# A change to a kernel

A Trainium2 kernel in raw Bass. Each change is traced through the code before it is run; then its result is given, and at the end why.

## The inputs

From the reference program:

~~~python
D_MODEL = 1024
BATCH = 1
SEQ = 256
DEPTH = 2
CTX_LEN = 256
GRID_W = 64
MLA_HEADS = 8
MLA_NOPE = 64
MLA_ROPE = 32
MLA_V = 64
MLA_QK = MLA_NOPE + MLA_ROPE
Q_LORA = 768
KV_LORA = 256
NA_HEADS = 8
NA_DIM = 64
NA_KH = 8
NA_KW = 16
D_FF = 4 * D_MODEL
N_BRANCH = 2
ROPE_BASE = 10000.0
ROPE_PAIRS = MLA_ROPE // 4
EPS = 1e-6
Q_BLOCK = 128
OFF_CQ = N_BRANCH * D_MODEL
OFF_CKV = OFF_CQ + Q_LORA
OFF_KR = OFF_CKV + KV_LORA
OFF_NA = OFF_KR + MLA_ROPE
IN_COLS = OFF_NA + 3 * NA_HEADS * NA_DIM
N_MEM = 256
GROUP_WIDTH = 512
D_MIX = 4 * GROUP_WIDTH
NORM_EPS = 1e-6
RET_HEADS = 4
RET_HEAD_DIM = 128
RET_CHUNK = 128
SSD_HEADS = 8
SSD_HEAD_DIM = 64
SSD_GROUPS = 2
SSD_STATE = 128
SSD_CONV = 4
SSD_CHUNK = 128
SSD_BC = SSD_GROUPS * SSD_STATE
SSD_CONV_DIM = GROUP_WIDTH + 2 * SSD_BC
SSD_NORM_GROUP = GROUP_WIDTH // SSD_GROUPS
DT_MIN = 1e-3
DT_MAX = 1e-1
A_INIT_MIN = 1.0
A_INIT_MAX = 16.0
SB_HEADS = 4
SB_HEAD_DIM = 128
SB_BLOCK = 128
MEM_HEADS = 4
MEM_HEAD_DIM = 128
def setup_inputs(seed=0):
    out = dict(first_inputs(seed))
    for name, value in second_inputs(seed + 1).items():
        if name != "x":
            out[name + "_2"] = value
    return out
def setup_inputs(seed=0):
    import zlib
    import numpy as np
    out = dict(_drawn_inputs(seed))
    spreads = {}
    factors = {'g_qa': 8.0,
     'g_mla_q': 8.0,
     'g_mla_k': 8.0,
     'g_na_q': 8.0,
     'g_na_k': 8.0,
     'rpb': 8.0,
     'pre_norm_g_2': 2.781,
     'post_norm_g_2': 4.782,
     'conv_b_2': 4.294,
     'd_skip_2': 200.0,
     'ssd_norm_g_2': 18.338,
     'mem_norm_g_2': 8.0}
    for name, (base, spread) in spreads.items():
        noise = np.random.default_rng([zlib.crc32(name.encode()), seed]).standard_normal(out[name].shape)
        drawn = base * np.exp(spread * noise) if base else spread * noise
        out[name] = jnp.asarray(drawn.astype(out[name].dtype))
    for name, factor in factors.items():
        out[name] = (out[name] * factor).astype(out[name].dtype)
    return out
~~~

## The kernel

This version passes the check below. Parts that the changes do not touch are left out, as marked.

~~~python
from contextlib import ExitStack
import numpy as np
import concourse.bass as bass
from concourse import mybir
F32 = mybir.dt.float32
ALU = mybir.AluOpType
ACT = mybir.ActivationFunctionType
AXX = mybir.AxisListType.X
P = 128
D, L, T, TC = 1024, 2, 256, 256
KT = D // P
TT = T + TC
# ... lines 13 to 15 left out
FF = 4 * D
EPS = 1e-6
RING, SLOT = 5, 2048
BANKS = 8
W2 = 384
GRID, KW, KH = 64, 16, 8
NEG = -1e30
AHEAD = 3
# ... lines 24 to 29 stand in the diff
GROUP = 3
GT = 8
NG = FF // P // GT
SPLIT = ("g1", "mo", "no", "g2", "out", "ff1", "ff2")
F32R = mybir.dt.float32r
RAW = 3
SMALL, SMALL_RAW, SMALL_HI = 1024, 6, 4
PLAIN2 = ("memk", "memv", "row", "uk", "uv")
SPLIT2 = ("cq", "ckv", "kr", "nq", "nk", "nv", "uq", "dt", "xbc", "rq", "rk", "sq", "sk", "mq", "rv", "sv", "gate", "out2")
PROJ2 = ([t for i in range(4) for t in (("xbc", 2 * i), ("sq", i), ("xbc", 2 * i + 1), (("rv", "sv")[i // 2], i % 2))]
         + [t for i in range(4) for t in (("rq", i), ("sk", i))] + [("dt",)]
         + [t for i in range(4) for t in (("rk", i), ("mq", i))])
C_CQ, C_CKV, C_KR, C_NA = 2 * D, 2 * D + QL, 2 * D + QL + KVL, 2 * D + QL + KVL + ROPE
(O_RQ, O_RK, O_RV, O_RG, O_XBC, O_Z, O_DT, O_SQ, O_SK, O_SV, O_SG, O_MQ, O_MG, _) = np.cumsum(
# ... lines 44 to 130 left out
def weight_chunks():
    chunks, place = [], {}
    for e in weight_entries():
        size = e[4] * len(e[5])
# ... lines 135 to 141 left out
def ring_slots(chunks):
    out, small, held, big, pairs = [], {}, [], {}, {}
    for i, (entries, _) in enumerate(chunks):
        kd = kind(entries[0][0])
        new = not i or (kind(chunks[i - 1][0][0][0]) == 1) != (kd == 1)
        if new and kd == 1:
            big = {a: [small[b][1] for b in (2 * a, 2 * a + 1)] for a in range(RAW)}
            pairs = {0: held, 1: None}
            slot, pair = -1, 1
# ... lines 151 to 154 left out
        if kd == 1:
            slot, pair = (slot + 1) % RAW, 1 - pair
# ... lines 157 to 170 left out
def columns(sizes):
    at, out = 0, {}
# ... lines 173 to 185 left out
def program(nc, dram, numbers):
    chunks, place = weight_chunks()
    ctx = ExitStack()
    with ctx:
        def sb(name, shape):
            return ctx.enter_context(nc.sbuf_tensor(name, shape, F32))
# ... lines 192 to 197 left out
        def signal(name, *key, by=1):
            s = sem(name)
            count[name] += by
            assert (name, *key) not in seen, (name, *key)
            seen[(name, *key)] = count[name]
            return s, by
        def event(name, *key):
            assert not numbers or (name, *key) in numbers, (name, *key)
            return sem(name), numbers.get((name, *key), 1)
        def buffers(ring_name, items):
            rings[ring_name], turn[ring_name], freed[ring_name] = items, 0, [None] * len(items)
        def take(eng, ring_name, key, until):
            s = turn[ring_name] % len(rings[ring_name])
            turn[ring_name] += 1
            if freed[ring_name][s] is not None:
                eng.wait_ge(*event(*freed[ring_name][s]))
            freed[ring_name][s] = until
            seen[("slot", ring_name, key)] = s
            return rings[ring_name][s]
        def chunk_used(i):
            return numbers.get(("chunk_used", i), ("none",))
        def given(ring_name, key):
            return rings[ring_name][numbers.get(("slot", ring_name, key), 0)]
        def bank(key):
            return given("bank", key)
        buffers("bank", [ctx.enter_context(nc.psum_tensor(f"bank{i}", [P, 512], F32)) for i in range(BANKS)])
# ... lines 224 to 232 left out
        sq_all = sb("sq", [P, 4, TT])
# ... lines 234 to 237 left out
        tmp_all = sb("tmp", [P, 4, TT])
# ... lines 239 to 242 left out
        silc = sb("silc", [P, 3, 16])
# ... lines 244 to 252 left out
        c_rows = sb("c_rows", [P, 2, D])
        mod_sum = sb("mod_sum", [P, L, 2, 48])
# ... lines 255 to 281 left out
        def loaded(i):
            return f"small_in{slots[i][1]}" if slots[i][0] > 1 else f"weights_in{slots[i][1]}"
# ... lines 284 to 288 left out
        def p(name, l=None):
            a, b = PARAMS[name]
            n = (b - a) // L if l is not None else b - a
            return par[:, a + (l or 0) * n:a + (l or 0) * n + n]
        def mod(l, s):
            return mod_ctx[:, l, :] if s else p("b_ada", l)
        def c(name):
            return con[:, CONST[name][0]:CONST[name][1]]
        ident, ones, pair, eps, one = c("ident"), c("ones"), c("pair"), c("eps"), c("one")
        cq = lowrank[:, 0:3072].rearrange("p (k t) -> p k t", k=6)
# ... lines 299 to 305 left out
        product = probT[:, :, :, :].rearrange("p a k t -> p a (k t)")
        product1 = prob_all[:, :, :].rearrange("p (a b) t -> p a (b t)", a=2)
        rows1 = lowrank[:, :].rearrange("p (a k) -> p a k", a=2)
        ada = wide[:, :].rearrange("p (j k c) -> p j k c", j=FIRST, k=KT)
        c_diag = lowrank[:, 0:2 * D]
        c_flat = c_rows[:, :, :].rearrange("p s k -> p (s k)")
# ... lines 312 to 319 left out
        at = 2048 + 8 * T
# ... lines 321 to 367 left out
        block = ctx.enter_context(nc.Block())
        @block.tensor
        def _(pe):
            used = {"chunk": -1, "open": set()}
            def next_bank(*key, until):
                return take(pe, "bank", key, until)
            def weights(*key):
# ... lines 375 to 379 left out
                slot = (small if slots[i][0] > 1 else ring)[:, slots[i][1], :]
                return slot[:, off:off + nk * w].rearrange("p (k w) -> p k w", k=nk)
            def split_weights(key):
                i, off, nk, w = place[key]
                if i != used["chunk"]:
                    used["chunk"] = i
                    pe.wait_ge(*event("w_lo", i))
                used["open"].add(i)
                if slots[i][0] == 3:
                    both = small_hi[:, slots[i][3], :], small_lo[:, slots[i][1], :]
                else:
                    both = [w_parts[slots[i][3]][:, a, :] for a in range(2)]
                return [v[:, off:off + nk * w].rearrange("p (k w) -> p k w", k=nk) for v in both]
# ... lines 393 to 404 left out
            def full(ins, *key, more=False):
                ins.then_inc(*signal("psum_full", *key))
                for i in used["open"]:
                    seen[("chunk_used", i)] = ("psum_full", *key)
                if not more:
                    used["open"] = set()
# ... lines 411 to 422 left out
            def sum_squares(name, l, n, w, stationary=ones):
                ps = next_bank("ss", name, l, until=("rs_log", name, l))
                if n > 2:
                    pe.wait_ge(*event("square_used", name, l, n - 3))
                for k in range(max(0, n - 2), n):
                    if k == n - 1 or n <= 2:
                        pe.wait_ge(*event("squared", name, l, k))
                    mm = pe.matmul(ps[:, 0:w], stationary, given("sq", (name, l, k))[:, 0:w],
                                   start=k == max(0, n - 2), stop=k == n - 1)
                full(mm, "ss", name, l)
# ... lines 433 to 485 left out
            def softmax_attention(tiles, until="y_copied", between=None, beyond=None):
                for i in range(len(tiles) + AHEAD):
                    if i < len(tiles):
                        g, u, nk, score, _ = tiles[i]
# ... lines 490 to 495 left out
                    if i >= AHEAD:
                        g, u, nk, _, _ = tiles[i - AHEAD]
                        pe.wait_ge(*event("probs", g, u))
                        ps = next_bank(g, "T", u, until=("probT", g, u))
                        for k in range(nk):
                            mm = pe.transpose(ps[:, P * k:P * k + P], given("prob", (g, u))[:, P * k:P * k + P], ident)
# ... lines 502 to 504 left out
                one_value(tiles[-1], until)
            def one_value(tile, until):
                g, u, _, _, value = tile
                pe.wait_ge(*event("probT", g, u))
# ... lines 509 to 542 stand in the diff
                    if l and k == 6:
                        half_sum("n1", l, 1)
# ... lines 545 to 550 stand in the diff
                    ps = next_bank(name, l, i, until=(copied_by(name, l), name, l, i))
                    full(split_linear(ps[:, 0:TT - c0], (name, l, i), h_hi1[:, :, c0:TT], h_lo1[:, :, c0:TT], None),
                         name, l, i)
                def project_heads(name, c0, behind=None):
                    for i in range(5):
# ... lines 556 to 561 left out
                def project_keys(behind=None):
                    for k in range(KT):
                        pe.wait_ge(*event("h_lo", "n1", l, len(streams(l)) - KT + k))
# ... lines 565 to 709 left out
            for lw in range(L):
# ... lines 711 to 870 left out
                sum_squares("n4", l, KT, T)
                if lw + 1 < L:
                    memory_keys(l + 1, 1)
                    memory_keys(l + 1, 2)
                    memory_values(l + 1, 0, 0)
                    sum_squares("n3", l + 1, KT, T)
                    memory_values(l + 1, 0, 1)
        @block.sync
# ... lines 879 to 892 stand in the diff
                        sp.wait_ge(*event("w_lo", j))
# ... lines 894 to 901 stand in the diff
        @block.gpsimd
        def _(pool):
            for l in range(L):
                pool.wait_ge(*event("psum_full", "mq", l, NH - 1))
                pool.dma_start(bias[:, :, :, :], dram["bias"][l]).then_inc(*signal("bias_in", l, by=16))
                for b in range(ROWS, 48 if l == 0 else 0):
                    if b < ROWS + 2:
                        pool.wait_ge(*event("psum_full", ("na", l), "T", 2 * NH - 1))
                    else:
                        pool.wait_ge(*event("row_used", 0, b - 2))
                    pool.dma_start(prob_all[:, 2 * (b % 2):2 * (b % 2) + 2, :].rearrange("p a t -> p (a t)"),
                                   dram["rows0"][b - ROWS]).then_inc(*signal(f"rows0_in{b % 2}", b, by=16))
                for j in range(ADA if l == 0 else 0):
                    if j == 0:
                        pool.wait_ge(*event("psum_full", "out", l, KT - 1, 1))
                    if j > 1:
                        pool.wait_ge(*event("row_used", 1, 2 * j - 3))
                    pool.dma_start(rows1[:, j % 2, :], dram["rows"][j]).then_inc(*signal(f"rows1_in{j % 2}", j, by=16))
            pool.wait_ge(*event("row_used", 1, 47))
            pool.dma_start(mem, dram["mem"]).then_inc(*signal("mem_in", by=16))
            pool.wait_ge(*event("psum_full", "out", L - 1, KT - 1))
            pool.dma_start(con2, dram["con2"]).then_inc(*signal("con2_in", by=16))
        @block.scalar
        def _(act):
            def rms(name, l, n, rows, w, used):
                r = take(act, "rs", (name, l), used)[0:rows, 0:w]
                act.wait_ge(*event("psum_full", "ss", name, l))
                act.activation(r, bank(("ss", name, l))[0:rows, 0:w], ACT.Ln, bias=eps[0:rows, :], scale=1.0 / n).then_inc(*signal("rs_log", name, l))
                act.wait_ge(*event("rs_log", name, l))
                act.activation(r, r, ACT.Exp, scale=-0.5).then_inc(*signal("rs", name, l))
            def square(name, l, k, n, src, rows=slice(0, P), kr=False):
                until = ("square_used", name, l, k) if k < n - 2 else ("psum_full", "ss", name, l)
                if (name, l, k) in (("n2", 0, KT - 3), ("n1", 1, KT - 3)):
                    until = (*until, 1)
                s = take(act, "sq", (name, l, k), until)
                if kr:
                    act.wait_ge(*event("kr_squared", l))
                    act.activation(s[NOPE:QK, :], krope[NOPE:QK, 1, :], ACT.Copy)
                act.activation(s[rows, 0:src.shape[-1]], src, ACT.Square).then_inc(*signal("squared", name, l, k))
            def half_square(name, l, k, a, done):
                s = take(act, "sq", (name, l, k), ("psum_full", "ss", name, l, 1)) if a == 0 else given("sq", (name, l, k))
                act.wait_ge(*event(*done, k, a))
                act.activation(s[:, cut[a]], x[:, k, cut[a]], ACT.Square).then_inc(*signal("squared", name, l, k, a))
            def half_rms(name, l, a, used):
                r = (take(act, "rs", (name, l), used) if a == 0 else given("rs", (name, l)))[:, cut[a]]
                act.wait_ge(*event("psum_full", "ss", name, l, a))
                act.activation(r, bank(("ss", name, l, a))[:, 0:T], ACT.Ln, bias=eps, scale=1.0 / D).then_inc(*signal("rs_log", name, l, a))
                act.wait_ge(*event("rs_log", name, l, a))
# ... lines 950 to 957 left out
                        half_square(name, l, KT - 1, 1, done)
                    high(k)
                half_rms(name, l, 1, used)
            def copy_values(name, l, i, t, dst, src_key):
# ... lines 962 to 971 stand in the diff
                        g, v, w = tiles[i - AHEAD]
                        act.wait_ge(*event("psum_full", g, "T", v))
                        if i - AHEAD >= 4:
                            last, u, _ = tiles[i - AHEAD - 4]
                            act.wait_ge(*event("psum_full", last, "Y", u // 2))
                        act.activation(probT[:, (v // 2) % 2, 0:w // P, P * (v % 2):P * (v % 2) + P],
                                           bank((g, "T", v))[:, 0:w].rearrange("p (k q) -> p k q", q=P), ACT.Copy).then_inc(*signal("probT", g, v))
                    if i < len(tiles):
                        g, u, w = tiles[i]
                        e = take(act, "prob", (g, u), ("psum_full", g, "T", u))
                        act.wait_ge(*event("neg_max", g, u))
                        act.activation(e[:, 0:w], bank((g, "S", u))[:, 0:w], ACT.Exp, bias=stat[:, u % 4, 0:1],
                                           accum_out=stat[:, u % 4, 1:2]).then_inc(*signal("exp", g, u))
                        if between:
                            between(g, u)
            def logistic(e, before, name, *key):
                act.wait_ge(*event(before, *key))
# ... lines 989 to 993 left out
            def split_weights(key, ahead=2):
                for i in range(split_next["at"], split_end(key, ahead)):
                    kd, slot, _, pair, before = slots[i]
                    split_next["at"] = i + 1
                    if kd not in (1, 3):
                        continue
                    size = chunks[i][1]
                    act.wait_ge(*event(loaded(i), i))
                    for j in before or []:
                        act.wait_ge(*event(*chunk_used(j)))
                    if before is None:
                        act.wait_ge(*event("h_lo", "h", l_now[0], KT - 1))
                    if kd == 3:
                        act.activation(small_hi[:, pair, 0:size], small[:, slot, 0:size], ACT.Copy).then_inc(*signal("w_hi", i))
                        continue
                    act.activation(w_parts[pair][:, 0, 0:size], ring[:, slot, 0:size], ACT.Copy).then_inc(*signal("w_hi", i))
            def split_quarter(i, q):
                _, slot, _, pair, before = slots[i]
                cols = slice(SLOT // 4 * q, SLOT // 4 * q + SLOT // 4)
                if q == 0:
                    split_next["at"] = i + 1
                    act.wait_ge(*event(loaded(i), i))
# ... lines 1016 to 1019 left out
                ins = act.activation(w_parts[pair][:, 0, cols], ring[:, slot, cols], ACT.Copy)
                if q == 3:
                    ins.then_inc(*signal("w_hi", i))
            act.preload_act_table_set("natural_log_exp_and_others")
            act.wait_ge(*event("par_in"))
            act.activation(silc[:, 0, :], p("c"), ACT.Exp, scale=-1.0).then_inc(*signal("c_exp"))
            act.wait_ge(*event("con_in"))
            for l in range(L):
# ... lines 1028 to 1030 left out
                def high_n2(k, a):
                    act.wait_ge(*event("scaled", "n2", l, k, a))
                    if k == 0:
                        act.wait_ge(*event("psum_full", "out", l, KT - 1, a))
                    act.activation(h_parts[:, 0, k, cut[a]], given("raw", ("n2", l, k, a))[:, cut[a]], ACT.Identity,
                                   bias=mod(l, a)[:, 24 + k:25 + k]).then_inc(*signal("h_hi", "n2", l, k, a))
                def norm2():
                    rms("n2", l, D, P, cw, ("scaled", "n2", l, KT - 1))
                    for k in range(KT):
                        act.wait_ge(*event("scaled", "n2", l, k))
                        if k == 0:
                            act.wait_ge(*event("psum_full", "out", l, KT - 1))
                        r = given("raw", ("n2", l, k))
                        for s in ((1, 0) if t0 == 0 else (0,)):
                            cols = slice((1 - s) * TC, (1 - s) * TC + TC)
                            ins = act.activation(h_parts[:, 0, k, cols], r[:, cols], ACT.Identity,
# ... lines 1047 to 1060 stand in the diff
                        square("n1", l, k, KT, x[:, k, :])
                    split_weights(("cq", l, 3), 1)
                def high_h(j):
                    k, _, both = streams(l)[j]
                    if l and j < KT:
                        act.wait_ge(*event("scaled", "n1", l, j))
                        act.activation(h_hi1[:, k, cut[0]], given("raw", ("n1", l, k))[:, cut[0]], ACT.Identity,
                                       bias=mod(l, 0)[:, k:k + 1]).then_inc(*signal("h_hi", "n1", l, j))
                        return
                    act.wait_ge(*event("scaled", "n1", l, j))
                    for s in both:
                        cols = slice((1 - s) * TC, (1 - s) * TC + TC)
                        ins = act.activation(h_hi1[:, k, cols], h[:, k, cols], ACT.Identity, bias=mod(l, s)[:, k:k + 1])
                    ins.then_inc(*signal("h_hi", "n1", l, j))
# ... lines 1075 to 1086 stand in the diff
                    if l and name in ("cq", "nq"):
                        act.wait_ge(*event("psum_full", name, l, i))
                        square(*key, bank((name, l, i))[:, 0:TT - c0])
                        act.activation(heads1[name][:, i, c0:TT], bank((name, l, i))[:, 0:TT - c0],
                                       ACT.Copy).then_inc(*signal("copied1", name, l, i))
                    else:
                        act.wait_ge(*event("copied", name, l, i))
                        square(*key, heads1[name][:, i, c0:TT])
                def head_rms(name, i, c0):
                    rms((name, i), l, ND, P, TT - c0, ("normed", (name, i), l, 0))
                def high_cq(k):
                    act.wait_ge(*event("normed", "cq", l, k))
                    act.activation(cq_hi[k][:, t0:TT], cq[:, k, t0:TT], ACT.Copy).then_inc(*signal("cq_hi", l, k))
# ... lines 1100 to 1109 left out
                def projected_keys(behind=None):
# ... lines 1111 to 1116 left out
                    act.activation(krope[NOPE:QK, 1, :], krope[NOPE:QK, 0, :], ACT.Square).then_inc(*signal("kr_squared", l))
# ... lines 1118 to 1171 left out
                for i in range(2 * KT + 1):
# ... lines 1173 to 1181 left out
                    if i:
                        before = (("g1", "g2")[(i - 1) % 2], l, (i - 1) // 2)
# ... lines 1184 to 1376 left out
        def _(dve):
# ... lines 1378 to 1385 left out
            def add_square(name, l, k, w):
                s, before = (given("sq", (name, l, j))[:, 0:w] for j in (k, k - 1))
                dve.wait_ge(*event("squared", name, l, k))
                if k > 1:
                    dve.wait_ge(*event("square_used", name, l, k - 2))
                else:
                    dve.wait_ge(*event("squared", name, l, 0))
                dve.tensor_tensor(s, s, before, ALU.add).then_inc(*signal("square_used", name, l, k - 1))
# ... lines 1394 to 1399 left out
            def softmax(tiles, y_out, between=None):
                for i in range(len(tiles) + AHEAD + 3):
# ... lines 1402 to 1417 left out
                    if i >= AHEAD + 3 and tiles[i - AHEAD - 3][1] % 2 == 0:
                        g, u, _ = tiles[i - AHEAD - 3]
# ... lines 1420 to 1423 left out
            def split_weights(key, ahead=2):
                for i in range(split_next["at"], split_end(key, ahead)):
                    kd, slot, _, pair, _ = slots[i]
                    split_next["at"] = i + 1
                    if kd not in (1, 3):
                        continue
                    size = chunks[i][1]
                    dve.wait_ge(*event("w_hi", i))
                    if kd == 3:
                        dve.tensor_tensor(small_lo[:, slot, 0:size], small[:, slot, 0:size],
                                          small_hi[:, pair, 0:size].bitcast(F32), ALU.subtract).then_inc(*signal("w_lo", i))
                        continue
                    dve.tensor_tensor(w_parts[pair][:, 1, 0:size], ring[:, slot, 0:size],
                                      w_parts[pair][:, 0, 0:size].bitcast(F32), ALU.subtract).then_inc(*signal("w_lo", i))
            def split_quarter(i, q):
                _, slot, _, pair, _ = slots[i]
# ... lines 1440 to 1443 left out
                ins = dve.tensor_tensor(w_parts[pair][:, 1, cols], ring[:, slot, cols],
                                        w_parts[pair][:, 0, cols].bitcast(F32), ALU.subtract)
                if q == 3:
                    ins.then_inc(*signal("w_lo", i))
# ... lines 1448 to 1453 left out
            then(dve.tensor_scalar(silc[:, 1, :], silc[:, 0, :], 1.0, None, ALU.add))
            then(dve.reciprocal(silc[:, 0, :], silc[:, 1, :]))
            dve.tensor_tensor(silc[:, 2, :], silc[:, 0, :], p("c"), ALU.mult).then_inc(*signal("silu_c"))
            dve.wait_ge(*event("con_in"))
            dve.wait_ge(*event("silu_c"))
            for m in range(16):
                ins = dve.tensor_scalar(c_diag[:, P * m:P * m + P], ident, silc[:, 2, 2 * (m % KT) + m // KT:2 * (m % KT) + m // KT + 1],
                                        None, ALU.mult)
                if m % 4 == 3:
# ... lines 1463 to 1469 stand in the diff
                if l:
                    w = rows1[:, b // 2 % 2, D * (b % 2):D * (b % 2) + D]
                    dve.wait_ge(*event(f"rows1_in{b // 2 % 2}", b // 2))
                elif b >= ROWS:
                    w = prob_all[:, 2 * (b % 2):2 * (b % 2) + 2, :].rearrange("p a t -> p (a t)")
                    dve.wait_ge(*event(f"rows0_in{b % 2}", b))
                else:
                    i = place["row", l, b][0]
# ... lines 1478 to 1491 stand in the diff
                dve.tensor_tensor(mod(l, 1)[:, late], mod_sum[:, l, 1, late], p("b_ada", l)[:, late],
                                  ALU.add).then_inc(*signal("late_mod", l))
# ... lines 1494 to 1502 stand in the diff
                    ins = dve.tensor_tensor(mod(l, s)[:, 2 * j:2 * j + 2], a[:, :, s], p("b_ada", l)[:, 2 * j:2 * j + 2],
                                            ALU.add)
                ins.then_inc(*signal("mod", l, j))
            def memory_gain(l, k, where="memn_h"):
                dve.tensor_scalar(memn[where][:, k, :], mem[:, k, :], p("mem", l - L)[:, k:k + 1], None,
                                  ALU.mult).then_inc(*signal(where, l, k))
            for l in range(L):
                t0 = q0(l)
                cw = TT - t0
                def scale_h(j):
                    k, _, both = streams(l)[j]
                    if l and j < KT:
                        r = take(dve, "raw", ("n1", l, k), ("h_lo", "n1", l, k))
                        dve.scalar_tensor_tensor(r[:, cut[0]], x[:, k, cut[0]], amp[:, 0, k, 0:1], given("rs", ("n1", l))[:, cut[0]],
                                                 ALU.mult, ALU.mult).then_inc(*signal("scaled", "n1", l, j))
                        return
                    for s in both:
                        cols = slice((1 - s) * TC, (1 - s) * TC + TC)
                        ins = dve.scalar_tensor_tensor(h[:, k, cols], x[:, k, cols], amp[:, 0, k, s:s + 1],
                                                       given("rs", ("n1", l))[:, cols], ALU.mult, ALU.mult)
                    ins.then_inc(*signal("scaled", "n1", l, j))
                def low_h(j):
                    k, _, both = streams(l)[j]
                    dve.wait_ge(*event("h_hi", "n1", l, j))
                    if l and j < KT:
                        if j == 0:
                            dve.wait_ge(*event("psum_full", "ff2", l - 1, NG - 1, KT - 1, 1))
                        dve.scalar_tensor_tensor(h_lo1[:, k, cut[0]], given("raw", ("n1", l, k))[:, cut[0]], mod(l, 0)[:, k:k + 1],
                                                 h_hi1[:, k, cut[0]].bitcast(F32), ALU.add,
                                                 ALU.subtract).then_inc(*signal("h_lo", "n1", l, j))
                        return
                    for s in both:
                        cols = slice((1 - s) * TC, (1 - s) * TC + TC)
                        ins = dve.scalar_tensor_tensor(h_lo1[:, k, cols], h[:, k, cols], mod(l, s)[:, k:k + 1],
# ... lines 1537 to 1548 stand in the diff
                    dve.scalar_tensor_tensor(x[:, n, cols], bank((*key, n, a))[:, 0:T], mod(key[1], a)[:, base + n:base + n + 1],
                                             x[:, n, cols], ALU.mult, ALU.add).then_inc(*signal(done, *key[1:], n, a))
                def half_add(norm, nl, a):
                    s, before = (given("sq", (norm, nl, j))[:, cut[a]] for j in (KT - 2, KT - 3))
                    dve.wait_ge(*event("squared", norm, nl, KT - 2, a))
                    dve.wait_ge(*event("square_used", norm, nl, KT - 4))
                    dve.tensor_tensor(s, s, before, ALU.add).then_inc(*signal("square_used", norm, nl, KT - 3, a))
                def closing_norm(base, done, norm, nl, scale, low, ahead, *key):
                    ahead(0)
                    closing_half(base, done, norm, nl, 0, KT - 2, *key)
                    add_square(norm, nl, KT - 3, TT)
# ... lines 1560 to 1578 left out
                def gains(which, g, l):
                    for s in range(2):
                        at = 8 + 24 * which
                        then(dve.scalar_tensor_tensor(amp[:, which, :, s], mod(l, s)[:, at:at + 8], 1.0, p(g, l),
                                                      ALU.add, ALU.mult))
                def ready_modulation():
                    late_modulation(1)
# ... lines 1586 to 1599 stand in the diff
                    closing_norm(40, "x_mlp", "n1", l, scale_h, low_h, lambda i: split_weights(("cq", l, i), 1),
                                 "ff2", l - 1, NG - 1)
                    dve.wait_ge(*event("rs", "n1", l, 1))
                def row_blocks(n):
                    for _ in range(n if l == 0 else 0):
                        row_block(0)
                def projected(name, i, c0):
                    split_weights((name, l, i), 3)
                    if not (l and name in ("cq", "nq")):
                        copy(name, l, i, heads1[name][:, i, c0:TT])
                def scale_head(name, i, c0):
                    gain = gq[:, 2 + l:3 + l] if name == "nq" else p("g_na_k", l)
                    dve.wait_ge(*event("squared", (name, i), l, 0))
# ... lines 1613 to 1646 left out
                def scale_cq():
                    dve.wait_ge(*event(copied_by("cq", l), "cq", l, 5))
# ... lines 1649 to 1738 left out
                for k in range(KT):
                    dve.wait_ge(*event("b_hi", "y", l, k))
                    ins = dve.tensor_tensor(b_parts[:, 1, k, t0:TT], y_heads(k)[:, t0:TT],
# ... lines 1742 to 1754 left out
                        dve.tensor_tensor(yg[:, n, t0:TT], given("tmp", ("g1", l, n))[:, 0:cw], e, ALU.add).then_inc(*signal("yg", l, n))
# ... lines 1756 to 1773 left out
                def residual(n, base, done, *key):
                    dve.wait_ge(*event("psum_full", *key))
                    for s in ((1, 0) if t0 == 0 else (0,)):
                        cols = slice((1 - s) * TC, (1 - s) * TC + TC)
                        ins = dve.scalar_tensor_tensor(
# ... lines 1779 to 1806 left out
                for k in range(KT + 1 if l else 0):
                    if k < KT:
                        r = take(dve, "raw", ("n2", l, k), ("h_lo", "n2", l, k))
                        for s in ((1, 0) if t0 == 0 else (0,)):
                            cols = slice((1 - s) * TC, (1 - s) * TC + TC)
                            ins = dve.scalar_tensor_tensor(
# ... lines 1813 to 1815 left out
                    if k:
# ... lines 1817 to 1819 left out
                        for s in ((1, 0) if t0 == 0 else (0,)):
                            cols = slice((1 - s) * TC, (1 - s) * TC + TC)
                            ins = dve.scalar_tensor_tensor(h_parts[:, 1, v, cols], r[:, cols], mod(l, s)[:, 24 + v:25 + v],
# ... lines 1823 to 2092 left out
def lay_out(a):
# ... lines 2094 to 2102 left out
    chunks, _ = weight_chunks()
    parts = []
    def block(key, src, l, k0, nk, cc):
        v = a[src][l, k0:k0 + P * nk][:, list(cc)]
        if key[0] == "row":
            return v.T.reshape(len(cc) // P, P, P * nk).transpose(1, 0, 2).reshape(P, -1)
        return v.reshape(nk, P, len(cc)).transpose(1, 0, 2).reshape(P, -1)
    for entries, size in chunks:
# ... lines 2111 to 2128 left out
    rows = T // GRID
    q, k = np.arange(T)[:, None], np.arange(T)[None, :]
    qr, qc, kr, kc = q // GRID, q % GRID, k // GRID, k % GRID
    kh = min(KH, rows)
    r_start = np.clip(qr - kh // 2, 0, rows - kh)
    c_start = np.clip(qc - KW // 2, 0, GRID - KW)
    inside = (kr >= r_start) & (kr < r_start + kh) & (kc >= c_start) & (kc < c_start + KW)
    dr = np.clip(kr - qr + KH - 1, 0, 2 * KH - 2)
    dc = np.clip(kc - qc + KW - 1, 0, 2 * KW - 2)
    bias = np.where(inside, a["rpb"][:, :, dr, dc], np.float32(NEG))
    bias = np.ascontiguousarray(bias.reshape(L, NH, 2, P, T).transpose(0, 3, 2, 1, 4)).astype(np.float32)
# ... lines 2140 to 2146 stand in the diff
            "x": feature_major(np.concatenate([a["ctx"][0], a["x"][0]])), **constants()}
def constants():
    i = np.arange(P)
    con = np.zeros((P, NCONST), np.float32)
    put = lambda arr, table, name, v, r=slice(0, P): arr.__setitem__((r, slice(*table[name])), v)
    put(con, CONST, "ident", np.eye(P))
    put(con, CONST, "ones", 1.0)
# ... lines 2154 to 2164 left out
    row = (t // GRID).astype(np.float32)[None, :] * inv[:, None]
# ... lines 2166 to 2185 left out
def kernel(**inputs):
# ... lines 2187 to 2189 left out
    def build(numbers):
        nc = bacc.Bacc("TRN2", target_bir_lowering=False, num_devices=1, dynamic_dma_scratch_size=1024)
        dram = {n: nc.dram_tensor(f"in_{n}", v.shape, F32, kind="ExternalInput").ap() for n, v in arrays.items()}
        dram["out"] = nc.dram_tensor("out_0", (P, KT, T), F32, kind="ExternalOutput").ap()
        return nc, program(nc, dram, numbers)
    _, numbers = build({})
# ... lines 2196 to 2200 left out
~~~

## The check

Each version is built for the chip and then run in the instruction-level simulator with its race detector on. The run must end, and the outputs must be finite and agree with the reference within bounds. A version can fail by a data race, a semaphore race, a deadlock, NaN or inf, wrong values, a read of memory that it has not written, or a refusal by the build. The simulator fills memory that was never written with NaN and refuses most reads of bytes that still belong to an earlier tile. The race detector takes semaphore waits and drains, with what follows from them, as order. Queue order serves between TensorE's matmuls and transposes, except in the row-tile case below; on another engine it does not order a compute instruction's write after an earlier compute instruction's read, whatever the distance. It also counts as data races, when nothing orders them, two engines on one PSUM bank and 32-partition quadrant, reads included; two matmuls from different row tiles of one tiling mode into one bank and quadrant; and two Pool instructions in which different Q7 cores both read or both write the same 16 partitions, the cores being counted from each operand's start partition. A wait on an engine's compute instruction covers its earlier compute instructions. Most reads of SBUF or PSUM bytes last written under another tensor's name are refused, padding included.

## Change 1, to the kernel above

~~~diff
--- before.py
+++ after.py
@@ -24,6 +24,7 @@
 GATES = [4, 5, 6, 7, 0, 1, 2, 3] + list(range(8, 16))
 ADA = 24
 FIRST = 8
+COLUMN_CHUNKS, ROW_CHUNKS = (4, 5, 0, 1, 2), (6, 7, 3)
 AFTER = {("cq", 4): 1, ("ckv", 0): 1, ("kr",): 1, ("nq", 1): 1, ("nq", 3): 1, ("nk", 1): 1, ("nk", 3): 1, ("uk", 3): 1,
          }
 ROWS = 2 * FIRST + 8
@@ -509,34 +510,49 @@
                 ps = next_bank(g, "Y", u // 2, until=(until, g, u // 2))
                 full(value(ps, u // 2), g, "Y", u // 2)
             def modulation(l, j):
-                if j < FIRST:
-                    pe.wait_ge(*event(f"ada_in{j % 4}", j))
-                    ps = next_bank("ada", l, j, until=("ada_copied", l, j))
-                    for k in range(KT):
-                        mm = pe.matmul(ps[0:2, 0:256], silc[:, 2, 2 * k:2 * k + 2], ada[:, j, k, :],
-                                       start=k == 0, stop=k == KT - 1)
-                    full(mm, "ada", l, j)
-                if j:
-                    ps = next_bank("adaT", l, j - 1, until=("mod", l, j - 1))
-                    row = given("tmp", ("ada", l, j - 1))
-                    pe.wait_ge(*event("ada_copied", l, j - 1))
-                    for i in range(2):
-                        mm = pe.transpose(ps[:, 2 * i:2 * i + 2], row[0:2, P * i:P * i + P], ident[0:2, 0:2])
-                    full(mm, "adaT", l, j - 1)
+                pe.wait_ge(*event(f"ada_in{j}", j))
+                ps = next_bank("ada", l, j, until=("ada_copied", l, j))
+                for k in range(KT):
+                    mm = pe.matmul(ps[0:2, 0:256], silc[:, 2, 2 * k:2 * k + 2], ada[:, j, k, :],
+                                   start=k == 0, stop=k == KT - 1)
+                full(mm, "ada", l, j)
+            def turn_modulation(l, j):
+                ps = next_bank("adaT", l, j, until=("mod", l, j))
+                row = given("tmp", ("ada", l, j))
+                pe.wait_ge(*event("ada_copied", l, j))
+                for i in range(2):
+                    mm = pe.transpose(ps[:, 2 * i:2 * i + 2], row[0:2, P * i:P * i + P], ident[0:2, 0:2])
+                mm.then_inc(*signal("psum_full", "adaT", l, j))
+            def first_norm():
+                for n in range(4):
+                    ps = next_bank("c_row", n, until=("c_row", n))
+                    pe.wait_ge(*event("c_diag", n))
+                    full(pe.matmul(ps[:, :], ones, c_diag[:, 512 * n:512 * n + 512], start=True, stop=True), "c_row", n)
+                modulation(0, 4)
+                modulation(0, 5)
+                turn_modulation(0, 4)
+                ps = next_bank("ss", "n1", 0, until=("rs_log", "n1", 0))
+                for k in range(4):
+                    pe.wait_ge(*event("squared", "n1", 0, k))
+                    mm = pe.matmul(ps[:, 0:TT], ones, given("sq", ("n1", 0, k))[:, 0:TT], start=k == 0, stop=False)
+                    mm.then_inc(*signal("square_summed", "n1", 0, k))
+                modulation(0, 0)
+                turn_modulation(0, 5)
+                pe.wait_ge(*event("square_used", "n1", 0, 5))
+                pe.matmul(ps[:, 0:TT], ones, given("sq", ("n1", 0, 6))[:, 0:TT], start=False, stop=False)
+                pe.wait_ge(*event("squared", "n1", 0, 7))
+                full(pe.matmul(ps[:, 0:TT], ones, given("sq", ("n1", 0, 7))[:, 0:TT], start=False, stop=True), "ss", "n1", 0)
+                modulation(0, 1)
+                turn_modulation(0, 0)
+                modulation(0, 2)
+                turn_modulation(0, 1)
             pe.wait_ge(*event("con_in"))
             for l in range(L):
                 t0 = q0(l)
                 cw = TT - t0
                 if l == 0:
                     pe.wait_ge(*event("silu_c"))
-                    for j in range(FIRST + 1):
-                        modulation(0, j)
-                if l == 0:
-                    sum_squares("n1", l, KT, TT)
-                for n in range(4 if l == 0 else 0):
-                    ps = next_bank("c_row", n, until=("c_row", n))
-                    pe.wait_ge(*event("c_diag", n))
-                    full(pe.matmul(ps[:, :], ones, c_diag[:, 512 * n:512 * n + 512], start=True, stop=True), "c_row", n)
+                    first_norm()
                 banks = [next_bank("cq", l, i, until=(copied_by("cq", l), "cq", l, i)) for i in range(GROUP)]
                 group_w = [split_weights(("cq", l, i)) for i in range(GROUP)]
                 for k in range(KT):
@@ -545,6 +561,8 @@
                     pe.wait_ge(*event("h_lo", "n1", l, k))
                     last = [split_product(banks[i][:, 0:cw], group_w[i], k, h_hi1[:, k, t0:TT], h_lo1[:, k, t0:TT], KT)
                             for i in range(GROUP)]
+                    if l == 0 and k == 0:
+                        turn_modulation(0, 2)
                 for i in range(GROUP):
                     full(last[i], "cq", l, i, more=i < GROUP - 1)
                 def project(name, i, c0):
@@ -879,14 +897,18 @@
         def _(sp):
             sp.dma_start(par[:, :], dram["par"]).then_inc(*signal("par_in", by=16))
             sp.dma_start(con[:, :], dram["con"]).then_inc(*signal("con_in", by=16))
-            for j in range(FIRST):
-                if j == 3:
-                    sp.dma_start(x[:, :, :], dram["x"]).then_inc(*signal("x_in", by=16))
-                if j > 3:
-                    sp.wait_ge(*event(f"ada_in{j % 4}", j - 4))
-                sp.dma_start(ada[:, j, :, :], dram["ada"][j]).then_inc(*signal(f"ada_in{j % 4}", j, by=16))
-            at = 0
-            for i, (_, size) in enumerate(chunks):
+            def first_chunk(j, after=None):
+                if after is not None:
+                    sp.wait_ge(*event(f"{'ada' if after in COLUMN_CHUNKS else 'rows'}_in{after}", after))
+                name = f"ada_in{j}" if j in COLUMN_CHUNKS else f"rows_in{j}"
+                sp.dma_start(ada[:, j, :, :], dram["ada"][j]).then_inc(*signal(name, j, by=16))
+            def first_x(a, after):
+                sp.wait_ge(*event(f"{'ada' if after in COLUMN_CHUNKS else 'rows'}_in{after}", after))
+                half = slice(KT // 2 * a, KT // 2 * a + KT // 2)
+                sp.dma_start(x[:, half, :], dram["x"][:, half, :]).then_inc(*signal(f"x_in{a}", by=16))
+            at = [0]
+            def weight_chunk(i):
+                size = chunks[i][1]
                 kd, slot, old, _, _ = slots[i]
                 for j in old:
                     if slots[j][0] == 1:
@@ -894,8 +916,22 @@
                     else:
                         sp.wait_ge(*event(*chunk_used(j)))
                 to = small if kd > 1 else ring
-                sp.dma_start(to[:, slot, 0:size], dram["w"][at:at + P * size].rearrange("(p s) -> p s", p=P)).then_inc(*signal(loaded(i), i, by=16))
-                at += P * size
+                sp.dma_start(to[:, slot, 0:size], dram["w"][at[0]:at[0] + P * size].rearrange("(p s) -> p s", p=P)).then_inc(*signal(loaded(i), i, by=16))
+                at[0] += P * size
+            first_chunk(4)
+            first_chunk(6)
+            first_chunk(5, 4)
+            first_chunk(7, 6)
+            first_x(0, 5)
+            first_chunk(0, 5)
+            first_x(1, 7)
+            first_chunk(1, 0)
+            for i in range(GROUP):
+                weight_chunk(i)
+            first_chunk(2, 1)
+            first_chunk(3, 7)
+            for i in range(GROUP, len(chunks)):
+                weight_chunk(i)
             sp.wait_ge(*event("x_out", 2 * L - 1, KT - 1))
             sp.dma_start(dram["out"], x2).then_inc(*signal("result_stored", by=16))
             sp.wait_ge(*event("result_stored"))
@@ -962,10 +998,13 @@
                 act.wait_ge(*event("psum_full", *src_key))
                 act.activation(dst, bank(src_key)[:, 0:dst.shape[-1]], ACT.Copy).then_inc(*signal("v_copied", name, l, i, t))
             def modulation(l, j):
-                if j < FIRST:
-                    row = take(act, "tmp", ("ada", l, j), ("psum_full", "adaT", l, j))
-                    act.wait_ge(*event("psum_full", "ada", l, j))
-                    act.activation(row[0:2, 0:256], bank(("ada", l, j))[0:2, 0:256], ACT.Copy).then_inc(*signal("ada_copied", l, j))
+                row = take(act, "tmp", ("ada", l, j), ("psum_full", "adaT", l, j))
+                act.wait_ge(*event("psum_full", "ada", l, j))
+                act.activation(row[0:2, 0:256], bank(("ada", l, j))[0:2, 0:256], ACT.Copy).then_inc(*signal("ada_copied", l, j))
+            def first_square(k):
+                until = ("square_summed", "n1", 0, k) if k < 4 else ("square_used", "n1", 0, max(k, 5) - 1) if k < 6 else ("psum_full", "ss", "n1", 0)
+                s = take(act, "sq", ("n1", 0, k), until)
+                act.activation(s, x[:, k, :], ACT.Square).then_inc(*signal("squared", "n1", 0, k))
             def softmax(tiles, between=None):
                 for i in range(len(tiles) + AHEAD):
                     if i >= AHEAD:
@@ -1047,14 +1086,21 @@
                                                  bias=mod(l, s)[:, 24 + k:25 + k])
                         ins.then_inc(*signal("h_hi", "n2", l, k))
                 if l == 0:
-                    for j in range(FIRST):
-                        modulation(0, j)
-                        if j == 3:
-                            act.wait_ge(*event("x_in"))
-                        if j > 3:
-                            square("n1", 0, 2 * j - 8, KT, x[:, 2 * j - 8, :])
-                            square("n1", 0, 2 * j - 7, KT, x[:, 2 * j - 7, :])
-                    split_weights(("cq", 0, GROUP), 1)
+                    for n in range(4):
+                        act.wait_ge(*event("psum_full", "c_row", n))
+                        act.activation(c_flat[:, 512 * n:512 * n + 512], bank(("c_row", n))[:, :], ACT.Copy).then_inc(*signal("c_row", n))
+                    modulation(0, 4)
+                    modulation(0, 5)
+                    act.wait_ge(*event("x_in0"))
+                    for k in range(4):
+                        first_square(k)
+                    modulation(0, 0)
+                    act.wait_ge(*event("x_in1"))
+                    for k in range(4, KT):
+                        first_square(k)
+                    rms("n1", l, D, P, TT, ("scaled", "n1", l, KT - 1))
+                    split_weights(("cq", 0, 0), GROUP)
+                    modulation(0, 1)
                 else:
                     for k in range(KT - 2):
                         act.wait_ge(*event("x_mlp", l - 1, NG - 1, k))
@@ -1075,12 +1121,11 @@
                 if l:
                     closing_norm("n1", l, ("x_mlp", l - 1, NG - 1), ("scaled", "n1", l, 2 * KT - 1), high_h)
                 else:
-                    rms("n1", l, D, P, TT, ("scaled", "n1", l, KT - 1))
                     for j in range(KT):
+                        if j == 2:
+                            modulation(0, 2)
+                        act.wait_ge(*(event("mod", 0, j // 2) if j < 6 else event("row_mod", 6)))
                         high_h(j)
-                for n in range(4 if l == 0 else 0):
-                    act.wait_ge(*event("psum_full", "c_row", n))
-                    act.activation(c_flat[:, 512 * n:512 * n + 512], bank(("c_row", n))[:, :], ACT.Copy).then_inc(*signal("c_row", n))
                 def projected(name, i, n, c0):
                     split_weights((name, l, i), 3)
                     key = ((name, i), l, 0, 1) if n == 1 else (name, l, i, n)
@@ -1463,7 +1508,28 @@
                     ins.then_inc(*signal("c_diag", m // 4))
             for i, (name, n) in enumerate((("g_mla_q", QK), ("g_na_q", ND))):
                 then(dve.tensor_scalar(gq[:, 2 * i:2 * i + 2], p(name), float(n) ** -0.5, None, ALU.mult))
-            row_next = [2 * FIRST, 0]
+            row_next, row_last = [2 * FIRST, 0], [None, None]
+            def first_row(b):
+                j = b // 2
+                w = ada[:, j, :, :].rearrange("p k c -> p (k c)")[:, D * (b % 2):D * (b % 2) + D]
+                dve.wait_ge(*event(f"rows_in{j}", j))
+                if row_last[0] is None:
+                    dve.wait_ge(*event("c_row", 3))
+                row_products(0, b, w)
+            def row_products(l, b, w):
+                if row_last[l] is not None:
+                    dve.wait_ge(*event("row_used", l, row_last[l]))
+                row_last[l] = b
+                for s in range(2):
+                    ins = dve.scalar_tensor_tensor((product1 if l else product)[:, s, :], w, 1.0, c_rows[:, s, :], ALU.mult, ALU.mult,
+                                                   accum_out=mod_sum[:, l, s, b:b + 1])
+                ins.then_inc(*signal("row_used", l, b))
+            def row_modulation(b, n):
+                cols = slice(b, b + n)
+                dve.wait_ge(*event("row_used", 0, b + n - 1))
+                for s in (1, 0):
+                    ins = dve.tensor_tensor(mod(0, s)[:, cols], mod_sum[:, 0, s, cols], p("b_ada", 0)[:, cols], ALU.add)
+                ins.then_inc(*signal("row_mod", b))
             def row_block(l):
                 b = row_next[l]
                 row_next[l] = b + 1
@@ -1478,14 +1544,7 @@
                     w = small[:, slots[i][1], :]
                     seen[("chunk_used", i)] = ("row_used", l, b)
                     dve.wait_ge(*event(loaded(i), i))
-                    if b == 2 * FIRST:
-                        dve.wait_ge(*event("c_row", 3))
-                if b > (0 if l else 2 * FIRST):
-                    dve.wait_ge(*event("row_used", l, b - 1))
-                for s in range(2):
-                    ins = dve.scalar_tensor_tensor((product1 if l else product)[:, s, :], w, 1.0, c_rows[:, s, :], ALU.mult, ALU.mult,
-                                                   accum_out=mod_sum[:, l, s, b:b + 1])
-                ins.then_inc(*signal("row_used", l, b))
+                row_products(l, b, w)
             def late_modulation(l):
                 dve.wait_ge(*event("row_used", l, 47))
                 late = slice(0 if l else 2 * FIRST, 48)
@@ -1494,9 +1553,6 @@
                 dve.wait_ge(*event("late_mod", l))
                 then(dve.tensor_tensor(mod(l, 0)[:, late], mod_sum[:, l, 0, late], mod(l, 0)[:, late], ALU.add))
             def modulation(l, j):
-                j -= 1
-                if j < 0:
-                    return
                 a = bank(("adaT", l, j))[:, 0:4].rearrange("p (n s) -> p n s", s=2)
                 dve.wait_ge(*event("psum_full", "adaT", l, j))
                 for s in (1, 0):
@@ -1537,12 +1593,17 @@
                                                        h_hi1[:, k, cols].bitcast(F32), ALU.add, ALU.subtract)
                     ins.then_inc(*signal("h_lo", "n1", l, j))
                 if l == 0:
-                    for j in range(FIRST + 1):
-                        modulation(0, j)
-                        if j > 4:
-                            for k in range(max(1, 2 * j - 10), min(KT - 1, 2 * j - 8)):
-                                add_square("n1", 0, k, TT)
-                    split_weights(("cq", 0, GROUP), 1)
+                    for b in range(12, 15):
+                        first_row(b)
+                    modulation(0, 4)
+                    first_row(15)
+                    row_modulation(12, 4)
+                    for k in (5, 6):
+                        s, before = (given("sq", ("n1", 0, i)) for i in (k, k - 1))
+                        dve.wait_ge(*event("squared", "n1", 0, k))
+                        dve.wait_ge(*(event("squared", "n1", 0, 4) if k == 5 else event("square_used", "n1", 0, 4)))
+                        dve.tensor_tensor(s, s, before, ALU.add).then_inc(*signal("square_used", "n1", 0, k - 1))
+                    modulation(0, 5)
                 def closing_half(base, done, norm, nl, a, n, *key):
                     cols = cut[a]
                     dve.wait_ge(*event("psum_full", *key, n, a))
@@ -1586,14 +1647,28 @@
                     gains(0, "g_attn", 1)
                     gains(1, "g_mlp", 1)
                 if l == 0:
-                    dve.wait_ge(*event("mod", l, FIRST - 1))
+                    dve.wait_ge(*event("mod", l, 5))
+                    dve.wait_ge(*event("row_mod", 12))
                     gains(0, "g_attn", 0)
+                    split_weights(("cq", 0, 0), GROUP)
+                    modulation(0, 0)
                     dve.wait_ge(*event("rs", "n1", l))
                     for j in range(KT + 1):
                         if j < KT:
                             scale_h(j)
+                        if j == 1:
+                            modulation(0, 1)
                         if j:
+                            if j < 7:
+                                dve.wait_ge(*event("mod", 0, (j - 1) // 2))
                             low_h(j - 1)
+                        if j in (4, 5):
+                            first_row(j + 2)
+                        if j == 4:
+                            modulation(0, 2)
+                        if j == 5:
+                            row_modulation(6, 2)
+                            dve.wait_ge(*event("row_mod", 6))
                 else:
                     split_weights(("ff2", l - 1, NG - 1, KT - 1))
                     ready_modulation()
@@ -2140,7 +2215,8 @@
     rows = np.ascontiguousarray(np.stack([
         block(("row",), "w_ada", 1, 0, KT, range(256 * j, 256 * j + 256)) for j in range(ADA)]))
     ada = np.ascontiguousarray(np.stack([
-        a["w_ada"][0][:, 256 * j:256 * j + 256].reshape(KT, P, 256).transpose(1, 0, 2) for j in range(FIRST)]))
+        block(("column",) if j in COLUMN_CHUNKS else ("row",), "w_ada", 0, 0, KT, range(256 * j, 256 * j + 256)).reshape(P, KT, 256)
+        for j in range(FIRST)]))
     rows0 = np.ascontiguousarray(np.stack([
         block(("row",), "w_ada", 0, 0, KT, range(P * b, P * b + P)) for b in range(ROWS, 48)]))
     return {"w": w, "par": par, "rows": rows, "rows0": rows0, "ada": ada, "bias": bias, "mem": feature_major(a["mem_2"][0]),
~~~

### Trace

1. Hunks in order.
- Constants: `COLUMN_CHUNKS = (4, 5, 0, 1, 2)`, `ROW_CHUNKS = (6, 7, 3)`.
- PE: `modulation` splits into `modulation` and `turn_modulation`. `first_norm` orders c_row, ada, adaT and ss. `turn_modulation(0, 2)` sits inside the cq group.
- SP: semaphores ada_in0, 1, 2, 4, 5, rows_in3, 6, 7 and x_in0, 1; weight DMAs become `weight_chunk`.
- ACT: c_row copies move first, `first_square` uses the sq ring, and high_h gains mod waits.
- DVE: `first_row`, `row_products`, `row_modulation`, two adds in place of the add_square chain, and the scale/low loop.
- Host: `ada` is packed by column or by row.

2. Host layout. A row chunk is `v.T.reshape(2, P, 1024).transpose(1, 0, 2)`, so partition p holds block 0 at 0..1023 and block 1 at 1024..2047. `first_row(12)`: j = 6, offset `D * (12 % 2)` = 0, giving weight columns 1536..1663, which is mod column 12. b = 15 gives j = 7, offset 1024, mod column 15. b = 6, 7 gives chunk 3. Column chunks keep the old (KT, P, 256) transpose. c_rows holds s = m // KT and k = m % KT, which matches `D` order. Values agree.

3. Coverage of the modulation. Columns 0..5 come from chunks 0, 1, 2; 6..7 from rows; 8..11 from chunks 4, 5; 12..15 from rows. `late` for l = 0 still begins at 16. All 48 are formed once.

4. SP. The waits form a chain over DMAs only: 4, 6, 5 after 4, 7 after 6, x0 after 5, 0 after 5, x1 after 7, 1 after 0, three weight chunks, 2 after 1, 3 after 7. No engine is waited on before chunk 3 is issued unless chunks 0..2 have `old` entries; they are the first chunks, so none can. Each new semaphore takes a single +16, so no two transfers share a count. `at[0]` advances in chunk order.

5. Banks, eight in rotation: c_row 0..3 in 0..3, ada4 in 4, ada5 in 5, adaT4 in 6, ss in 7, ada0 in 0 (waits c_row 0), adaT5 in 1, ada1 in 2, adaT0 in 3, ada2 in 4 (waits ada_copied 4), adaT1 in 5 (ada_copied 5). cq 0..2 take 6 (mod 4), 7 (rs_log), 0 (ada_copied 0). adaT2 takes 1 (mod 5). The ss group stays open in bank 7 while ada0 and adaT5 start in 0 and 1. A `first_mm` clears only its own bank by the Trainium skill's PSUM page, so neither ss nor cq partial sums lose their bits.

6. Does the turn inside the group end the weight bookkeeping too early? `turn_modulation` signals psum_full directly and not through `full`, so `used["open"]` survives until the last cq `full`.

7. Squares, four slots. Squares 0..3 go to slots 0..3; 4 waits square_summed 0, and 7 waits square_summed 3. DVE makes sq5 += sq4 (square_used 4), then sq6 += sq5 (square_used 5). PE sums 0, 1, 2, 3, 6 and 7, all eight squares. Question: sq5's release is `max(k, 5) - 1` = 4, while the second add still reads sq5 until square_used 5. The next taker of slot 1 is a later ACT square, after `rms`, whose wait on psum_full ss follows PE's wait on square_used 5. The release is too weak as written, yet the order holds through that chain.

8. Ring tmp, four slots: 4, 5, 0, 1 fill it, and 2 reuses the first after psum_full adaT4, long signalled. Each reader goes through `given`.

9. Deadlock walk.
- PE reaches ss only after ACT's squares 0..3; ACT's `modulation(0, 0)` needs ada0, which follows those ss matmuls.
- DVE's adds need squared 4..6, and ACT gets them after ada0 and x_in1.
- DVE `modulation(0, 5)` needs adaT5, issued before PE's square_used wait.
- rms follows ss. ACT then splits chunks, and DVE splits after gains.
- `modulation(0, 1)` on ACT needs ada1, which follows ss. adaT0 needs ada_copied 0 (early). ada2 comes before adaT1.
- PE's cq weights need w_lo 0..2, given before DVE's `modulation(0, 0)`.

10. The h loop. j = 1: scale_h(1), mod 1, wait mod 0, low_h(0) needing h_hi 0, for which ACT needs mod 0 and scaled 0. PE then runs k = 0 and turns adaT2, which needs ada_copied 2; ACT does that at its j = 2 before waiting mod 1. j = 4: low_h(3), first_row(6), mod 2. j = 5: wait mod 2, low_h(4) with ACT's j = 4 waiting the same mod 2, first_row(7), row_mod 6. j = 7: low_h(6) needs h_hi 6, and ACT waits row_mod 6, already signalled. No cycle.

11. Weight splits. The call `split_weights(("cq", l, i), 1)` for l = 1 suggests the end is the key's chunk plus `ahead`; `split_end` itself is left out. Under that reading chunks 0..2 are split first and chunk 3 at `projected("cq", 1, ...)`, ahead of PE's cq 3. ACT and DVE make the same call.

12. Row products. b = 12 waits c_row 3 and rows_in6. Each later block waits row_used of its predecessor before overwriting `product`: 13 after 12, 6 after 15, 16 after 7. The dropped c_row wait in `row_block` is covered by b = 12 on the same engine. `row_modulation(12, 4)` waits row_used 15. gains waits mod 5, which counts after mod 4, and row_mod 12.

13. `row_modulation` with s = 1 reads b_ada and with s = 0 reads and writes those bytes, with nothing between. This is a write after an earlier read on DVE. It is a genuine question: queue order does not serve, and `late_modulation` does wait there. In the printed `modulation`, which runs in the passing version, the second instruction has exactly this form: it reads the same columns itself and then overwrites them. The form was therefore examined by the detector and not reported; the column count differs (4 or 2 against 2). Residual doubt stays.

14. Lifetime of `ada`, a view of `wide`. PE's ada2 and DVE's reads of chunk 3 now come later than rs. cq copies need psum_full cq, hence h_lo 7, after first_row(7). What shares `wide` with h, h_hi1, h_lo1 or small_hi is left out, so overlap there cannot be checked. The total of semaphores, up by several, is also unseen.

15. x halves: ACT waits x_in0 for k < 4 and x_in1 for the rest. DVE reads x after rs, which follows both.

16. Weighing. No certain fault was found. The largest doubts are the write over b_ada in `row_modulation` (step 13) and the unseen aliasing of `wide` (step 14), each a data race if real. The riskiest new access is DVE's late read of ada chunk 3, closed by `dve.wait_ge(*event(f"rows_in{j}", j))` on arrival and by h_lo 7 for writes after the cq group. The forecast is a pass.

Verdict before the run: it passes the check (chance of passing: 71 in 100).

### Result

The version passed the check.

## Why change 1 passed

A near version failed with a semaphore race:

~~~text
SemaphoreRace: Activation (I-14128) waits for semaphore $168 x_in >= 16, which can be met by SP (I-13350) (incremented it to 16) and also by SP (I-13354) (incremented it to 32): on hardware the wait may pass after either.
~~~

From that version to this one:

~~~diff
--- before.py
+++ after.py
@@ -511,5 +511,5 @@
                 full(value(ps, u // 2), g, "Y", u // 2)
             def modulation(l, j):
-                pe.wait_ge(*event("ada_in", j))
+                pe.wait_ge(*event(f"ada_in{j}", j))
                 ps = next_bank("ada", l, j, until=("ada_copied", l, j))
                 for k in range(KT):
@@ -523,5 +523,5 @@
                 for i in range(2):
                     mm = pe.transpose(ps[:, 2 * i:2 * i + 2], row[0:2, P * i:P * i + P], ident[0:2, 0:2])
-                full(mm, "adaT", l, j)
+                mm.then_inc(*signal("psum_full", "adaT", l, j))
             def first_norm():
                 for n in range(4):
@@ -900,11 +900,11 @@
             def first_chunk(j, after=None):
                 if after is not None:
-                    sp.wait_ge(*event(f"{'ada' if after in COLUMN_CHUNKS else 'rows'}_in", after))
-                name = "ada_in" if j in COLUMN_CHUNKS else "rows_in"
+                    sp.wait_ge(*event(f"{'ada' if after in COLUMN_CHUNKS else 'rows'}_in{after}", after))
+                name = f"ada_in{j}" if j in COLUMN_CHUNKS else f"rows_in{j}"
                 sp.dma_start(ada[:, j, :, :], dram["ada"][j]).then_inc(*signal(name, j, by=16))
             def first_x(a, after):
-                sp.wait_ge(*event("ada_in" if after in COLUMN_CHUNKS else "rows_in", after))
+                sp.wait_ge(*event(f"{'ada' if after in COLUMN_CHUNKS else 'rows'}_in{after}", after))
                 half = slice(KT // 2 * a, KT // 2 * a + KT // 2)
-                sp.dma_start(x[:, half, :], dram["x"][:, half, :]).then_inc(*signal("x_in", a, by=16))
+                sp.dma_start(x[:, half, :], dram["x"][:, half, :]).then_inc(*signal(f"x_in{a}", by=16))
             at = [0]
             def weight_chunk(i):
@@ -1092,9 +1092,9 @@
                     modulation(0, 4)
                     modulation(0, 5)
-                    act.wait_ge(*event("x_in", 0))
+                    act.wait_ge(*event("x_in0"))
                     for k in range(4):
                         first_square(k)
                     modulation(0, 0)
-                    act.wait_ge(*event("x_in", 1))
+                    act.wait_ge(*event("x_in1"))
                     for k in range(4, KT):
                         first_square(k)
@@ -1513,5 +1513,5 @@
                 j = b // 2
                 w = ada[:, j, :, :].rearrange("p k c -> p (k c)")[:, D * (b % 2):D * (b % 2) + D]
-                dve.wait_ge(*event("rows_in", j))
+                dve.wait_ge(*event(f"rows_in{j}", j))
                 if row_last[0] is None:
                     dve.wait_ge(*event("c_row", 3))
~~~

The riskiest place is the load of `x`, now two DMAs. `first_x(0, 5)` waits for chunk 5 and `first_x(1, 7)` for chunk 7; the second never waits for the first. Both can be in flight together. The passing code signals `f"x_in{a}"`, so `act.wait_ge(*event("x_in0"))` can be met only by the first half, and `x_in1` only by the second.

The near version signalled both halves on `x_in`. Its message shows that: Activation (I-14128) waits for `x_in >= 16`, which SP (I-13350), raising it to 16, or SP (I-13354), raising it to 32, could meet. The column chunks also shared one semaphore there, and the row chunks another, but SP waits for 4 before 5, 5 before 0, 0 before 1 and 1 before 2, and for 6 before 7 and 7 before 3, so each earlier count was complete. The message does not name them. The diff also takes `full` out of `turn_modulation`: inside the cq group that call would have set `chunk_used` of the open chunks to the `adaT` signal and emptied `used["open"]`, which the message does not name either.

The deciding rule is in the message and also on the Trainium skill's page "DMA: Bandwidth & Descriptors": each engine's share adds one, so two transfers in flight on one semaphore can fill a count before either has fully landed. Of the other risks, the printed waits of the c_row, square and modulation chains show no cycle.

On a chip. No chip run of this version is shown, and a pass in the simulator leaves that open.

The trace in hindsight. Step 4 decided it: "Each new semaphore takes a single +16". Step 9 is false: "PE reaches ss only after ACT's squares 0..3"; each matmul waits for its own square, so the group starts at `squared` 0. Step 14 is false: "PE's ada2 and DVE's reads of chunk 3 now come later than rs"; the ada2 matmuls wait for `ada_in2` and `ada_copied` 4, not rs; only chunk 3's reads follow rs. The result settles, for the checker, the doubts of steps 13 and 14 over `b_ada` and `wide`. Steps 4 (no `old` entries), 11 (`split_end`) and 14 rested on left-out lines or a guess. Step 4 did not say that the x halves are the unordered pair.

To carry over. When a change splits one DMA load into several, check whether the next is ordered after one has landed or after the wait that counts that one; if neither, each needs its own semaphore unless every wait counts them all, since a wait for part of a shared count can be met by the wrong transfer.
